# A change to a kernel

A Trainium2 kernel in raw Bass. Each change is traced through the code before it is run; then its result is given, and at the end why.

## The inputs

From the reference program:

~~~python
D_MODEL = 1024
BATCH = 1
SEQ = 256
DEPTH = 2
GRID_W = 64
CTX_LEN = 256
N_HEADS = 8
N_KV_HEADS = 2
HEAD_DIM = 128
Q_PER_KV = N_HEADS // N_KV_HEADS
ROPE_THETA = 10000.0
Q_BLOCK = 128
GLA_HEADS = 4
GLA_DK = D_MODEL // 2 // GLA_HEADS
GLA_DV = D_MODEL // GLA_HEADS
GLA_RANK = 16
GLA_TAU = 16.0
GLA_CHUNK = 64
CONV_CH = D_MODEL
CONV_WIDTH = 31
D_FF = -(-8 * D_MODEL // (3 * 256)) * 256
ALPHA = (2.0 * DEPTH) ** 0.25
BETA = (8.0 * DEPTH) ** -0.25
NORM_EPS = 1e-6
ATT_Q = N_HEADS * HEAD_DIM
ATT_KV = N_KV_HEADS * HEAD_DIM
GLA_K = GLA_HEADS * GLA_DK
GLA_V = GLA_HEADS * GLA_DV
N_BRANCH = 3
MEM_SPLITS = (ATT_KV, ATT_KV, GLA_K, GLA_V, 2 * GLA_RANK)
REST_SPLITS = (ATT_Q, GLA_K, GLA_V, 2 * CONV_CH, N_BRANCH * D_MODEL)
MEM_COLS = sum(MEM_SPLITS)
IN_COLS = MEM_COLS + sum(REST_SPLITS)
HEAD_DIM_2 = 64
FOX_HEADS = 4
NSA_HEADS = 8
NSA_KV_GROUPS = 2
DIL_HEADS = 4
MIX_WIDTH = (FOX_HEADS + NSA_HEADS + DIL_HEADS) * HEAD_DIM_2
ROPE_THETA_2 = 500000.0
def setup_inputs(seed=0):
    out = dict(first_inputs(seed))
    for name, value in second_inputs(seed + 1).items():
        if name != "x":
            out[name + "_2"] = value
    return out
def setup_inputs(seed=0):
    import zlib
    import numpy as np
    out = dict(_drawn_inputs(seed))
    spreads = {}
    factors = {'ctx': 3.836,
     'c_ctx': 3.323,
     'b_ada': 3.673,
     'q_norm': 39.428,
     'k_norm': 42.207,
     'gla_w_a2': 8.0,
     'gla_b_a': 5.391,
     'gla_norm': 60.843,
     'conv_b_dw': 8.0,
     'conv_ln_g': 31.841,
     'conv_ln_b': 28.435,
     'b_nsa_gate_2': 8.0,
     'cmp_pos_k_2': 4.086,
     'conv_b_2': 4.732}
    for name, (base, spread) in spreads.items():
        noise = np.random.default_rng([zlib.crc32(name.encode()), seed]).standard_normal(out[name].shape)
        drawn = base * np.exp(spread * noise) if base else spread * noise
        out[name] = jnp.asarray(drawn.astype(out[name].dtype))
    for name, factor in factors.items():
        out[name] = (out[name] * factor).astype(out[name].dtype)
    return out
~~~

## The kernel

This version passes the check below. Parts that the changes do not touch are left out, as marked.

~~~python
from contextlib import ExitStack
import numpy as np
import concourse.bass as bass
from concourse import mybir
ALU = mybir.AluOpType
ACT = mybir.ActivationFunctionType
AXX = mybir.AxisListType.X
F32 = mybir.dt.float32
F32R = mybir.dt.float32r
BF16 = mybir.dt.bfloat16
I32 = mybir.dt.int32
P = 128
# ... lines 13 to 15 left out
NSLOT = 6
# ... lines 17 to 36 left out
    def up(self, *label):
        self.n += self.step
        self.at[label] = self.n
        return self.sem, self.step
    def also(self, *label):
        self.at[label] = self.n
    def to(self, *label):
        return self.sem, (self.at[label] if self.final else self.at.get(label, 1))
# ... lines 45 to 47 left out
    def wait_ge(self, sem, value):
        if self.reached.get(sem, 0) < value:
            self.reached[sem] = value
            self.engine.wait_ge(sem, value)
# ... lines 52 to 67 left out
def of(t, at=0, n=512):
    if len(t.shape) == 3:
        return lambda k, c: t[:, k, c]
    return lambda k, c: t[:, at + n * k + c.start:at + n * k + c.stop]
def among(*tiles):
    return lambda k, c: tiles[k][:, c]
def program(nc, A, out):
    with ExitStack() as ctx:
# ... lines 76 to 83 left out
        HT, at_ht = placed("HT", [P, 8, 512])
        MG, at_mg = placed("MG", [P, 8, 512])
# ... lines 86 to 88 left out
        CM = sb("CM", [P, 8, P])
        Z, at_z = placed("Z", [P, 7168])
        CG = Z[:, 0:5120]
        LGX = Z[:, 5120:7168].rearrange("p (k n) -> p k n", k=4)
        RINGL = over("RINGL", [P, NSLOT, 1024], at_ring)
        HTR = over("HTR", [P, 8, 512], at_ht)
        HTH = over("HTH", [P, 8, 512], at_z)
        ZR = over("ZR", [P, 7168], at_z)
        WH1 = over("WH1", [P, 3, 1024], at_z + 4 * 4096)
        MGR = over("MGR", [P, 8, 512], at_mg)
# ... lines 99 to 101 left out
        ARR = over("ARR", [P, 20480], at_ar)
        ROPE = sb("ROPE", [P, 2, 256])
        COL = sb("COL", [P, NCOL + 4])
        MOD = sb("MOD", [P, 2, 48, 2])
# ... lines 106 to 113 left out
        ONES, M1024, M256, M128, IDENT, R1, R2, _ = (CM[:, i, :] for i in range(8))
        EPS_COL = COL[:, NCOL:NCOL + 1]
        XA, CA, BOTH = slice(0, 256), slice(256, 512), slice(0, 512)
        X = XA
        SEQS = ((0, XA), (1, CA))
        def cols_of(l):
            return BOTH if l == 0 else XA
# ... lines 121 to 130 left out
        sums_in, masks_in, rope_in = (signal(n, 16) for n in ("sums_in", "masks_in", "rope_in"))
        wa_in, cvw_in, cg_in, pos_in, w2_in = (signal(n, 16) for n in ("wa_in", "cvw_in", "cg_in", "pos_in", "w2_in"))
        block_in = [signal(f"block_in{i}", 16) for i in range(NSLOT)]
        out_done = signal("out_done", 16)
        p_block, p_ada, p_norm, p_gla, p_att, p_mix = (
            signal(n) for n in ("pe_block", "pe_ada", "pe_norm", "pe_gla", "pe_att", "pe_mix"))
        a_upper, a_ada, a_norm, a_gla, a_att, a_merge, a_ffn, a_mix = (
            signal(n) for n in ("act_upper", "act_ada", "act_norm", "act_gla", "act_att", "act_merge", "act_ffn",
                                "act_mix"))
        d_ada, d_norm, d_gla, d_att, d_conv, d_merge, d_ffn, d_mix = (
            signal(n) for n in ("dve_ada", "dve_norm", "dve_gla", "dve_att", "dve_conv", "dve_merge", "dve_ffn",
                                "dve_mix"))
        g_lower, g_ht, g_norm = signal("pool_lower"), signal("pool_ht"), signal("pool_norm")
        RINGS = {"WH0": WH0, "WH1": WH1, "WH2": WH2}
        blocks, phases, splits = [], [], []
        bank_of, stage_block = {}, {}
# ... lines 147 to 156 left out
        LGS = [LGX, view(12288, 4, 512)]
# ... lines 158 to 174 left out
        LU = [ARR[:, 16384 + 512 * i:16896 + 512 * i].rearrange("p (k n) -> p k n", k=4) for i in range(2)]
        LL = [ZR[:, 5120:7168].rearrange("p (k n) -> p k n", k=4),
# ... lines 177 to 183 left out
        MXC, NMC, DEN, REC = (SM[:, 64 + 16 * i:80 + 16 * i] for i in range(4))
# ... lines 185 to 188 left out
        HA = (of(ARR), of(HTR))
        HB = (of(HTH), of(HTR))
        HN = (of(HTH2), of(HTR))
        QP = (of(ARR, 8192), of(ARR, 4096))
        YS = [[Z[:, 512 * i:512 * i + 512] for i in range(5)] + [WA[:, 0, :], RS[:, 1, :], RS[:, 2, :]],
              [AR[:, 4352 + 512 * i:4608 + 512 * i] for i in range(4)] + [ROWS[:, 256 * i:256 * i + 256] for i in range(4)]]
        YS_FIRST = ROPE[:, :, :].rearrange("p s n -> p (s n)")
        ZS = [XT[:, :, 0:512], XT[:, :, 256:512]]
        TAP_SUM = banks[7]
# ... lines 198 to 204 stand in the diff
        RTMP = [AR[:, 16384 + 512 * i:16896 + 512 * i] for i in range(2)]
        QK = view(0, 16, 256)
        VX = AR[:, 4096:5632].rearrange("p (t h n) -> p t h n", t=2, h=6)
# ... lines 208 to 233 left out
        MX, NMX, DN, RC = (SM[:, 32 + 48 * i:80 + 48 * i].rearrange("p (u q) -> p u q", q=2) for i in range(4))
# ... lines 235 to 240 left out
        UNITS = [("fox", h % 2, h // 2, 2 + h // 2, h // 2, h // 2, None, ONE) for h in range(4)]
# ... lines 242 to 258 left out
        def norm_parts(nid, cols):
            return ((0, XA), (1, CA)) if nid == ("m", 1, 1) else ((1, cols),)
        def part(nid, k, p):
            return (*nid, k) if p else (*nid, k, "x")
        def gla_heads(l):
            return [(l, seq, h) for seq in ((1, 0) if l == 0 else (0,)) for h in range(4)]
# ... lines 265 to 268 left out
        def tensor(e):
# ... lines 270 to 308 left out
            def project(name, l, ct, src, ready, cols, until, kt_total=8, order=range(8)):
                n_cols = cols.stop - cols.start
                o = take(name, l, ct, until=until)[:, 0:n_cols]
                hi, lo = src
# ... lines 313 to 325 left out
            def group(l, items, src, ready, cols):
                hi, lo = src
                work = []
                for name, ct, until in items:
                    o = take(name, l, ct, until=until)[:, 0:cols.stop - cols.start]
                    work.append((name, ct, o, *load(A[name][l, ct, :, 0:1024], 1024, lower=False)))
                for k in range(8):
                    pe.wait_ge(*ready(k))
                    for name, ct, o, n, up, low in work:
                        mm(o, up[:, k * P:k * P + P], hi(k, cols), k == 0, False)
                        mm(o, up[:, k * P:k * P + P], lo(k, cols), False, False)
                for name, ct, o, n, up, low in work:
                    pe.wait_ge(*g_lower.to(n))
                    for k in range(8):
                        t = mm(o, low[:, k * P:k * P + P], hi(k, cols), False, k == 7)
                    t.then_inc(*p_block.up(n))
                    p_block.also(name, l, ct)
                    stage_block[name, l, ct] = n
            def project_tok(name, l, g, tiles, width, per, src, ready, until, after=lambda q: None):
                os_ = [take(name, l, g, t, until=until(t)) for t in tiles]
                hi, lo = src
# ... lines 347 to 360 left out
            def ada_rows(a):
# ... lines 362 to 364 left out
                for q in range(4):
                    n, w, _ = load(A["w_ada"][l, 4 * g + q, :, :], 1024, False)
# ... lines 367 to 377 left out
            def fill(n):
                for _ in range(n):
                    a, lo, hi = ada_at
                    if a < hi:
                        if a - 2 >= lo:
                            ada_turn(a - 2)
                        ada_rows(a)
                        ada_at[0] += 1
# ... lines 386 to 429 left out
            def gla_projections(l, ready):
                qcols = cols_of(l)
                hi, lo = HA
# ... lines 433 to 575 left out
            def att_projections(l, ready):
                items = att_items(l)
                def raw(i):
                    name, ct, _, cols, _ = items[i]
# ... lines 580 to 592 left out
                    out_of_strips(o, RSA[i % 4], n).then_inc(*p_att.up("scale", l, i))
# ... lines 594 to 640 left out
            def merge(l, branch, name, src, ready_h, ready, beside=None):
                cols = cols_of(l)
                for ct in range(8):
                    project("w_gates", l, 8 * branch + ct, HB, ready_h, cols, (a_merge, "gate", l, branch, ct))
                    project(name, l, ct, src, ready, cols, (d_merge, "y", l, branch, ct))
                    if beside is not None:
                        next(beside, None)
# ... lines 648 to 678 left out
            for l in range(DEPTH):
# ... lines 680 to 702 left out
                fill(1)
                if not last:
                    attend(l, "c", 256, 256, 2)
                    fill(1)
                attend(l, "x", 0, 0, 4)
                merge(l, 0, "w_att_o", QP, h2, lambda k: d_merge.to("qp", l, "x", k))
                fill(1)
                for ct in range(8):
                    project("w_r", l, ct, HB, h2, cols, (a_merge, "r", l, ct))
                norms = conv_norm(l)
                merge(l, 1, "w_gla_o", OP, h2, lambda k: d_merge.to("op", l, k), norms)
                for _ in norms:
                    pass
# ... lines 716 to 722 stand in the diff
                layernorm(("p", l, 1), XT, lambda k: pe.wait_ge(*d_merge.to("res", l, "w_out", k)), cols)
                layernorm(("m", l, 2), XT, lambda k: pe.wait_ge(*a_norm.to("post", l, 1, k)), cols)
                h3 = lambda k: g_norm.to("lo", "m", l, 2, k)
                group(l, (("w_ff_gate", 0, (a_ffn, "gate", l, 0)), ("w_ff_up", 0, (d_ffn, "ff", l, 0)),
                          ("w_ff_gate", 1, (a_ffn, "gate", l, 1))), HB, h3, cols)
                for j in range(1, NFF):
                    if j > 1:
                        project("w_ff_gate", l, j, HB, h3, cols, (a_ffn, "gate", l, j))
                    project("w_ff_up", l, j, HB, h3, cols, (d_ffn, "ff", l, j))
                    if j % 4 == 3:
                        fill(1)
                for ct in range(8):
                    residual(l, "w_ff_down", ct, FP, lambda k: d_ffn.to("lo", l, k), NFF)
                layernorm(("p", l, 2), XT, lambda k: pe.wait_ge(*d_merge.to("res", l, "w_ff_down", k)), cols)
                if not last:
                    fill_all()
                    ring("WH0")
                    layernorm(("m", l + 1, 1), XT, lambda k: pe.wait_ge(*a_norm.to("post", l, 2, k)), BOTH)
# ... lines 741 to 807 left out
            def compress_hidden(l, a, half):
# ... lines 809 to 812 left out
                for c in (2 * half, 2 * half + 1):
                    n, w, _ = load(A["w_cmp"][l, 4 * a + c], 1024, False)
# ... lines 815 to 858 left out
            def attention2(l, h):
                def weigh(u):
                    kind, par, q, k, v, o_, br, _ = UNITS[u]
# ... lines 862 to 948 left out
        def scalar(e):
# ... lines 950 to 952 left out
            def uppers(n):
                while up_at[0] < min(n + 1, up_end[0]):
                    b = up_at[0]
                    up_at[0] += 1
                    _, width, name, j, before = blocks[b]
# ... lines 958 to 975 left out
            def copy(out_, in_, f=ACT.Copy, bias=0.0, scale=1.0):
                return e.activation(out_, in_, f, bias=bias, scale=scale)
# ... lines 978 to 982 left out
            def fill(n):
                for _ in range(n):
                    a, lo, hi = ada_at
                    if a < hi:
                        if a - 1 >= lo:
                            ada_row(a - 1)
                        ada_at[0] += 1
# ... lines 990 to 995 left out
            def layernorm(nid, dst, cols, done, then=None):
# ... lines 997 to 999 left out
                copy(MEAN[:, 0:n // 4], ps("means", *nid)[:, 0:n // 4]).then_inc(*a_norm.up("mean", *nid))
                fill(1)
                for h in range(4):
                    ks = slice(2 * h, 2 * h + 2)
                    act.wait_ge(*d_norm.to("sub", *nid, h))
                    copy(SQN[:, ks, 0:n], dst[:, ks, cols], ACT.Square).then_inc(*a_norm.up("sq", *nid, h))
                fill(1)
                act.wait_ge(*p_norm.to("var", *nid))
                root(RSTD[:, 0:n // 4], ps("var", *nid)[:, 0:n // 4], done).then_inc(*a_norm.up("sd", *nid))
                if then is not None:
                    then()
            def modulate(nid, cols, shift, scale, upper, done, then):
                l = nid[1]
                if nid == ("m", 0, 1):
                    layernorm(nid, HT, cols, done)
                    fill_all()
                    then()
# ... lines 1017 to 1032 stand in the diff
                for k in range(8):
                    act.wait_ge(*d_norm.to("mul", *nid, k))
                    copy(XT[:, k, cols], XT[:, k, cols], ACT.Identity, col(f"ln{i}_b", l, k),
                         col(f"ln{i}_g", l, k)).then_inc(*a_norm.up("post", l, i, k))
            def gla_gates(l, seq, tile):
                for d in range(2):
                    act.wait_ge(*p_gla.to("z", l, seq, tile, d))
                    if tile:
                        act.wait_ge(*d_gla.to("lg", l, seq, 0, d))
                    elif seq == 0:
                        act.wait_ge(*d_gla.to("lg", l, 1, 1, d))
                    else:
                        act.wait_ge(*d_merge.to("glu", l, 6 + d))
                    copy(G2[d], ps("z", l, seq, tile, d), ACT.Abs).then_inc(*a_gla.up("abs", l, seq, tile, d))
                for d in range(2):
                    act.wait_ge(*a_gla.to("abs", l, seq, tile, d))
                    copy(G2[d], G2[d], ACT.Exp, scale=-1.0).then_inc(*a_gla.up("gexp", l, seq, tile, d))
# ... lines 1050 to 1052 left out
            def gla_projections(l):
                qcols = cols_of(l)
                product("glr", l)
                copy(GLRT[0:32, :], ps("glr", l)[0:32, :]).then_inc(*a_gla.up("glr", l))
                for ct in range(4):
# ... lines 1058 to 1063 stand in the diff
                    product("w_vg", l, g)
                    for t in range(4):
                        copy(VG[:, t, g * 512:g * 512 + 512], ps("w_vg", l, g, t)).then_inc(*a_gla.up("vg", l, g, t))
                    gla_gates(l, 1 - g, 1)
# ... lines 1068 to 1075 stand in the diff
                    copy(KW[:, 2 * d + tile, :], ps("decay", l, d, tile), ACT.Exp, scale=1.0 / 16).then_inc(
                        *a_gla.up("decay", l, d, tile))
                    product("w_qg", l, ct)
                    copy(QG[:, ct, qcols], ps("w_qg", l, ct)[:, 0:qcols.stop], scale=SCALE1).then_inc(
# ... lines 1080 to 1096 stand in the diff
                        for i in range(2):
                            act.wait_ge(*p_gla.to("sums", *heads[n], i))
                            if n:
                                act.wait_ge(*p_gla.to("cross", *heads[n - 1]))
                                act.wait_ge(*d_gla.to("qst", *heads[n - 1]))
                            copy(XE[:, 4 * i:4 * i + 4, :], ps("sums", *heads[n], i).rearrange("p (k n) -> p k n", k=4),
                                 ACT.Exp, scale=1.0 / 16).then_inc(*a_gla.up("sums", *heads[n], i))
                    for c in range(4):
                        act.wait_ge(*p_gla.to("level", l, u, c))
                        if u >= 2:
                            act.wait_ge(*p_gla.to("gram", l, u - 2))
                        copy(MGF[:, 1792 * tile + c * 448:1792 * tile + c * 448 + 448],
# ... lines 1109 to 1115 stand in the diff
                        act.wait_ge(*g_ht.to(l))
                        act.wait_ge(*p_gla.to("value", l, seq, h))
# ... lines 1118 to 1124 stand in the diff
                        gla_root(l, 1)
                    if i < units:
                        levels(i)
                    if i == units:
# ... lines 1129 to 1131 left out
                    if l == 0 and i == 8:
                        fill(1)
                    if l == 0 and i == 11:
                        gla_squares(l, 1)
            def gla_squares(l, seq):
                act.wait_ge(*p_gla.to("value", l, seq, 3))
# ... lines 1138 to 1146 left out
            def att_projections(l):
                items = att_items(l)
                def raw(i):
                    name, ct, dst, cols, _ = items[i]
# ... lines 1151 to 1175 left out
            def attend(l, who, q0, nk):
                n = nk * P
                def weigh(u):
# ... lines 1179 to 1182 left out
                    e.activation(SQ[u % 5][:, 0:n], ps("score", l, who, u)[:, 0:n], ACT.Exp, bias=NMC[:, c],
                                 scale=SCALE1, accum_out=DEN[:, c]).then_inc(*a_att.up("exp", l, who, u))
# ... lines 1185 to 1192 left out
                def values(u):
                    if u % 2:
                        h = u // 2
                        act.wait_ge(*p_att.to("av", l, who, h))
                        copy(QP[0](h, slice(q0, q0 + 256)), ps("av", l, who, h)[:, 0:256]).then_inc(
                            *a_att.up("av", l, who, h))
                pipe([weigh, lambda u: None, lambda u: None, turn_over, values], 16)
            def glu(l):
                n = cols_of(l).stop
                for ct in range(8):
                    product("w_glu", l, 8 + ct)
                    if ct >= 2:
# ... lines 1205 to 1210 stand in the diff
                    product("w_gates", l, 8 * branch + ct)
                    ahead(name, l, ct)
                    if ct >= 2:
                        act.wait_ge(*d_merge.to("sum", l, branch, ct - 2))
                    elif branch == 0:
                        act.wait_ge(*p_att.to("turn", l, "x", 15))
                    else:
                        act.wait_ge(*d_merge.to(*[None, ("og", l, 7), ("sum", l, 1, 7)][branch]))
                    copy(TMP[ct % 2][:, 0:n], ps("w_gates", l, 8 * branch + ct)[:, 0:n], ACT.Sigmoid).then_inc(
# ... lines 1220 to 1225 stand in the diff
                act.wait_ge(*p_block.to("w_att_o", l, 7))
                for ct in range(8):
                    product("w_r", l, ct)
                    act.wait_ge(*d_merge.to(*(("og", l, ct - 2) if ct >= 2 else ("sum", l, 0, 7))))
                    copy(TMP[ct % 2][:, 0:n], ps("w_r", l, ct)[:, 0:n], ACT.Silu).then_inc(*a_merge.up("r", l, ct))
                    act.wait_ge(*d_merge.to("og", l, ct))
                    copy(OP[0](ct, cols), OG[:, ct, cols]).then_inc(*a_merge.up("op", l, ct))
            def conv_norm(l):
                cols = cols_of(l)
                n = cols.stop
                yield
                yield
                act.wait_ge(*p_norm.to("cmeans", l))
                copy(MEAN[:, 0:n // 4], ps("cmeans", l)[:, 0:n // 4]).then_inc(*a_merge.up("cmean", l))
# ... lines 1240 to 1277 left out
                        copy(FTMP[j % 3][:, 0:n], ps("w_ff_gate", l, j)[:, 0:n], ACT.Silu).then_inc(
                            *a_ffn.up("gate", l, j))
# ... lines 1280 to 1290 left out
            def exact(l, lo, hi):
                copy(ZR[:, lo:hi], CG[:, lo:hi]).then_inc(*a_gla.up("exact", l, lo))
# ... lines 1293 to 1297 left out
            for l in range(DEPTH):
# ... lines 1299 to 1310 left out
                def next_inputs():
                    phase(2 * l + 1)
                    act.wait_ge(*g_ht.to(l))
                    for k in LATE_FIRST[0:6]:
                        copy(HB[0](k, BOTH), HT[:, k, BOTH]).then_inc(*a_norm.up("hi", "h", l, k))
                gla_outputs(l, next_inputs)
                act.wait_ge(*d_gla.to("gram", l, 2 * len(gla_heads(l)) - 1))
                for k in LATE_FIRST[6:8]:
                    copy(HB[0](k, BOTH), HT[:, k, BOTH]).then_inc(*a_norm.up("hi", "h", l, k))
                fill(1)
                att_projections(l)
                fill(1)
                if not last:
                    attend(l, "c", 256, 2)
                    fill(1)
                attend(l, "x", 0, 4)
                merge(l, 0, "w_att_o")
                fill(1)
                gated(l)
                norms = conv_norm(l)
                merge(l, 1, "w_gla_o", norms)
                for _ in norms:
# ... lines 1333 to 1343 stand in the diff
                post(l, 1, cols, d_conv.to("cmul", l, 7))
                modulate(("m", l, 2), cols, 3, 4, HB[0], d_norm.to("mul", "p", l, 1, 7),
                         lambda: uppers(stage_block["w_ff_gate", l, 1]))
                ffn(l)
                residual(l, "w_ff_down", 5)
                if last:
                    post(l, 2, cols, d_norm.to("mul", "m", l, 2, 7), lambda: phase(4))
                else:
                    post(l, 2, cols, d_norm.to("mul", "m", l, 2, 7))
                    fill_all()
                    modulate(("m", 1, 1), BOTH, 0, 1, HA[0], d_norm.to("mul", "p", 0, 2, 7), lambda: phase(2))
            def normed(nid, then):
                l, i = nid
                for k in range(8):
                    if l == 0 and i == 1:
                        act.wait_ge(*a_norm.to("post", 1, 2, k))
# ... lines 1360 to 1421 left out
            def attention2(l):
                def weigh(u):
# ... lines 1424 to 1426 left out
                    for qt, w in HALVES:
                        t = e.activation(PQ[u % 4][:, w], ps("w2", l, u)[:, w], ACT.Exp, bias=NMX[:, u, qt:qt + 1],
                                         scale=SCALE2, accum_out=DN[:, u, qt:qt + 1])
# ... lines 1430 to 1436 left out
                def values(u):
                    kind, par, q, k, v, o_, br, _ = UNITS[u]
# ... lines 1439 to 1443 left out
                def upper(u):
                    kind, par, q, k, v, o_, br, _ = UNITS[u]
                    if par and kind != "win":
                        act.wait_ge(*(d_mix if kind == "sel" else a_mix).to("mix", l, u))
                        copy(MP2[0](o_, X), MIX[:, o_, :]).then_inc(*a_mix.up("mp", l, o_))
# ... lines 1449 to 1496 left out
                    copy(conv_tile(j), ps("w_up", l, j)[:, 0:256], ACT.Identity, col("conv_b_2", l, j),
                         CVW[:, 88 + j:89 + j]).then_inc(*a_ffn.up("conv", l, j))
# ... lines 1499 to 1517 left out
        def vector(e):
            dve = Waits(e)
            ada_at = [0, 0, 0]
            def tt(out_, a, b, op):
                return e.tensor_tensor(out_, a, b, op)
# ... lines 1523 to 1538 left out
            def fill(n):
                for _ in range(n):
                    a, lo, hi = ada_at
                    if a < hi:
                        if a - 2 >= lo:
                            ada_mod(a - 2)
                        ada_at[0] += 1
# ... lines 1546 to 1567 left out
            def lowers(nid, full, upper, lower, cols, order=range(8)):
                for k in order:
                    dve.wait_ge(*a_norm.to("hi", *nid, k))
                    tt(lower(k, cols), full[:, k, cols], upper(k, cols), ALU.subtract).then_inc(
                        *d_norm.up("lo", *nid, k))
            def modulate(nid, cols, shift, scale):
                l = nid[1]
                def affine(p, c, k):
                    if c.start == XA.start:
                        dve.wait_ge(*d_ada.to("one", 12 * l + 2 * scale + 1))
                        dve.wait_ge(*d_norm.to("mul", *part(nid, k, p)))
                        ts(HT[:, k, XA], HT[:, k, XA], MOD[:, l, 8 * scale + k, 0:1], MOD[:, l, 8 * shift + k, 0:1],
                           ALU.mult, ALU.add).then_inc(*d_norm.up("aff", *nid, k))
# ... lines 1581 to 1585 left out
                else:
                    layernorm(nid, XT, HT, cols, affine)
            def gla_gates(l, seq, tile):
                for d in range(2):
                    dve.wait_ge(*a_gla.to("gln", l, seq, tile, d))
                    stt(LGS[seq][:, 2 * tile + d, :], ps("z", l, seq, tile, d), 0.0, G2[d], ALU.min,
                        ALU.subtract).then_inc(*d_gla.up("lg", l, seq, tile, d))
            def gla_weigh(l, d, tile):
                w = KW[:, 2 * d + tile, :]
# ... lines 1595 to 1612 stand in the diff
                    e.tensor_copy(SM[:, 32:33], XE[:, 0, 127:128])
                    e.tensor_copy(SM[:, 33:34], XE[:, 5, 0:1]).then_inc(*d_gla.up("ends", *heads[n]))
                    dve.wait_ge(*d_gla.to("ends", *heads[n]))
                    for tile in range(2):
# ... lines 1617 to 1621 left out
                    t.then_inc(*d_gla.up("xe", *heads[n]))
                    if heads[n][1] == 0:
                        dve.wait_ge(*d_gla.to("xe", *heads[n]))
                        if n >= 2:
                            dve.wait_ge(*p_gla.to("value", *heads[n - 2]))
# ... lines 1627 to 1629 left out
                        ts(qst[:, 1, 0:128], XE[:, 1, :], SM[:, 33:34], None, ALU.mult).then_inc(
                            *d_gla.up("qst", *heads[n]))
                    else:
                        d_gla.also("qst", *heads[n])
                def levels(u):
# ... lines 1635 to 1637 left out
                    q, k = qk(n, tile)
                    ex = EX[tile]
                    dve.wait_ge(*a_gla.to("level", l, u, 1))
                    tt(ex[:, 0:7, :], ex[:, 0:7, :], bc(q, 1, 7), ALU.mult)
# ... lines 1642 to 1648 stand in the diff
                    if n >= 2:
                        dve.wait_ge(*p_gla.to("value", *heads[n - 2]))
                    o = ps("cross", *heads[n])
                    e.tensor_copy(at[:, 0, 128:256], o[:, 0:128])
                    e.tensor_copy(at[:, 1, 0:128], o[:, 128:256]).then_inc(*d_gla.up("cross", *heads[n]))
                def grams(u):
# ... lines 1655 to 1659 left out
                    dve.wait_ge(*p_gla.to("gram", l, u))
                    tt(dst, b2[:, 384:512], DIAG2, ALU.mult).then_inc(*d_gla.up("diag", l, u))
                    for i in range(7):
                        src = (b1 if i < 4 else b2)[:, (i % 4) * P:(i % 4) * P + P]
# ... lines 1664 to 1670 stand in the diff
                        gla_scaled(l, 1)
                    if i < units:
                        levels(i)
                    if i:
                        grams(i - 1)
                    if 0 < i < units:
                        beside(side, 1 + l)
                    if l == 0 and i == 8:
                        fill(1)
                    if l == 0 and i == 13:
                        gla_reciprocal(l, 1)
            def gla_reciprocal(l, seq):
                dve.wait_ge(*a_gla.to("gsd", l, seq))
                e.reciprocal(GRS[seq], GRS[seq]).then_inc(*d_gla.up("grstd", l, seq))
            def gla_scaled(l, seq):
                for h in range(4):
                    dve.wait_ge(*p_gla.to("gscale", l, seq, h // 2))
# ... lines 1688 to 1692 left out
            def att_projections(l, side):
# ... lines 1694 to 1698 left out
                def scale(i):
                    _, _, dst, cols, g = items[i]
# ... lines 1701 to 1725 left out
            def attend(l, who, q0, nk):
# ... lines 1727 to 1734 left out
                def scale(u):
# ... lines 1736 to 1784 left out
            def glu(l, side):
                n = cols_of(l).stop
                for ct in range(8):
                    first = l == 0 and ct == 5
                    dve.wait_ge(*a_merge.to("glu", l, ct))
                    tt(YS_FIRST if first else YS[l][ct], ps("w_glu", l, ct)[:, 0:n], G2[ct % 2][:, 0:n],
                       ALU.mult).then_inc(*d_merge.up("glu", l, ct))
                    if not first:
                        d_merge.also("y", l, ct)
                    if ct:
                        beside(side, 6 if l else 9)
            def gates(l, side):
                n = ((34, 9, 10, 9), (40, 11, 12, 11))[l]
                for i in range(4):
                    beside(side, n[i])
                    gla_gates(l, 1 - i // 2, i % 2)
                    if i == 0:
                        fill(1)
                if l == 0:
                    dve.wait_ge(*p_gla.to("z", l, 0, 1, 1))
                    dve.wait_ge(*d_merge.to("glu", l, 5))
                    e.tensor_copy(YS[0][5], YS_FIRST).then_inc(*d_merge.up("y", l, 5))
# ... lines 1807 to 1814 stand in the diff
                for ct in range(8):
                    m, tp = MG[:, ct, cols], TMP[ct % 2][:, 0:n]
                    y = ps(name, l, ct)[:, 0:n]
                    if side is not None:
                        beside(side, n_side)
                    dve.wait_ge(*a_merge.to("gate", l, branch, ct))
                    dve.wait_ge(*p_block.to(name, l, ct))
                    if branch == 0:
                        tt(m, tp, y, ALU.mult).then_inc(*d_merge.up("y", l, branch, ct))
                    else:
                        tt(tp, tp, y, ALU.mult).then_inc(*d_merge.up("y", l, branch, ct))
# ... lines 1826 to 1831 stand in the diff
                for ct in range(8):
                    beside(side, 3)
                    o = OG[:, ct, cols]
                    dve.wait_ge(*a_merge.to("r", l, ct))
                    tt(o, o, TMP[ct % 2][:, 0:n], ALU.mult).then_inc(*d_merge.up("og", l, ct))
                    dve.wait_ge(*a_merge.to("op", l, ct))
                    tt(OP[1](ct, cols), o, OP[0](ct, cols), ALU.subtract).then_inc(*d_merge.up("op", l, ct))
            def conv_norm(l):
                cols = cols_of(l)
                n = cols.stop
                yield True
                yield True
# ... lines 1844 to 1846 left out
                for h in range(4):
                    z = ZS[l][:, 2 * h:2 * h + 2, 0:n]
                    tt(z, z, mean, ALU.subtract).then_inc(*d_conv.up("csub", l, h))
# ... lines 1850 to 1930 left out
            for l in range(DEPTH):
# ... lines 1932 to 1937 left out
                side = taps(l)
# ... lines 1939 to 1941 left out
                if l == 0:
                    dve.wait_ge(*masks_in.to("all"))
# ... lines 1944 to 1947 left out
                fill(1)
                if not last:
                    attend(l, "c", 256, 2)
                    fill(1)
                attend(l, "x", 0, 4)
                merge(l, 0, "w_att_o", side, 6)
                fill(1)
                gated(l, side)
                beside(side, 1000)
                norms = conv_norm(l)
                merge(l, 1, "w_gla_o", norms, 1)
                beside(norms, 1000)
# ... lines 1960 to 1968 stand in the diff
                layernorm(("p", l, 1), XT, XT, cols)
                modulate(("m", l, 2), cols, 3, 4)
                ffn(l, tables() if last else None)
                residual(l, "w_ff_down")
                layernorm(("p", l, 2), XT, XT, cols)
                if not last:
                    fill_all()
                    modulate(("m", 1, 1), BOTH, 0, 1)
            def normed(nid, name):
                l, i = nid
                dve.wait_ge(*a_norm.to("rsd", *nid))
                r = RSTD[:, 0:64]
                e.reciprocal(r, r).then_inc(*d_norm.up("rrstd", *nid))
                r = ps("rrstd", *nid)[:, 0:256]
                dve.wait_ge(*p_norm.to("rrstd", *nid))
                for k in range(8):
                    stt(HT[:, k, X], XT[:, k, X], col(name, l, k), r, ALU.mult, ALU.mult).then_inc(
# ... lines 1986 to 2048 left out
            def attention2(l):
# ... lines 2050 to 2057 left out
                def scale(u):
                    kind, par, q, k, v, o, br, _ = UNITS[u]
# ... lines 2060 to 2082 left out
                def values(u):
                    kind, par, q, k, v, o_, br, _ = UNITS[u]
# ... lines 2085 to 2090 left out
                def lower(u):
                    kind, par, q, k, v, o_, br, _ = UNITS[u]
                    if par and kind != "win":
                        dve.wait_ge(*a_mix.to("mp", l, o_))
                        tt(MP2[1](o_, X), MIX[:, o_, :], MP2[0](o_, X), ALU.subtract).then_inc(*d_mix.up("mp", l, o_))
# ... lines 2096 to 2128 left out
                    tp, b = conv_tile(j), ps("w_up", l, j)
# ... lines 2130 to 2156 left out
        def gpsimd(e):
            pool = Waits(e)
            low_at = [0]
            def lowers(n):
                while low_at[0] < n:
                    b = low_at[0]
                    low_at[0] += 1
                    _, width, name, j, _ = blocks[b]
                    if name is None:
                        continue
                    pool.wait_ge(*a_upper.to(b))
# ... lines 2168 to 2179 stand in the diff
                    e.tensor_tensor(HN[1](k, X), HT[:, k, X], HN[0](k, X), ALU.subtract).then_inc(
# ... lines 2181 to 2199 stand in the diff
            sp = Waits(e)
            load_at = [0]
            def loads(n):
                while load_at[0] < n:
                    b = load_at[0]
                    load_at[0] += 1
                    i = b % NSLOT
                    if b >= NSLOT:
                        sp.wait_ge(*p_block.to(b - NSLOT))
                    e.dma_start(RING[:, i, 0:blocks[b][1]], blocks[b][0]).then_inc(*block_in[i].up(b))
            e.dma_start(CM[:, :, :], A["cm"]).then_inc(*const_in.up("cm"))
            e.dma_start(COL[:, :], A["cols"]).then_inc(*const_in.up("cols"))
            e.dma_start(SM[:, 0:16], A["cc"]).then_inc(*const_in.up("all"))
            e.dma_start(XT[:, :, 0:256], A["x"]).then_inc(*x_in.up("x"))
            e.dma_start(XT[:, :, 256:512], A["ctx"]).then_inc(*x_in.up("all"))
            loads(19)
# ... lines 2216 to 2222 stand in the diff
            e.dma_start(CG[:, 0:3072], A["cg"][:, 0:3072]).then_inc(*masks_in.up("all"))
            loads(stage_block["w_conv_o", 0, 4])
            sp.wait_ge(*d_conv.to("cp", 0, 7))
            e.dma_start(XT[:, :, 0:256], A["x"]).then_inc(*x_again.up("x"))
            e.dma_start(XT[:, :, 256:512], A["ctx"]).then_inc(*x_again.up("all"))
            loads(stage_block["w_ff_gate", 0, 0])
# ... lines 2229 to 2231 left out
            loads(stage_block["w_glu", 1, 4])
            sp.wait_ge(*p_block.to("w_ff_down", 0, 7))
            e.dma_start(CG[:, :], A["cg"]).then_inc(*cg_in.up(0))
            loads(stage_block["w_ff_gate", 1, 2])
            sp.wait_ge(*a_norm.to("hi", "m", 1, 2, 7))
            e.dma_start(AR[:, 256:512].bitcast(I32), A["pos"].partition_broadcast(P)).then_inc(*pos_in.up("all"))
            loads(stage_block["w_ff_down", 1, 7] + NSLOT)
            sp.wait_ge(*p_block.to("w_ff_down", 1, 7))
# ... lines 2240 to 2303 left out
def shape_constants_2():
# ... lines 2305 to 2313 left out
    parts = ((0, 0), (128, 0), (128, 128))
# ... lines 2315 to 2346 left out
def arrange(inp):
# ... lines 2348 to 2361 left out
    cut = lambda lo, n: w[:, :, lo:lo + n]
# ... lines 2363 to 2385 left out
    kc, vc, ks, vs, kw, vw = kv
# ... lines 2387 to 2427 left out
~~~

## The check

Each version is built for the chip and then run in the instruction-level simulator with its race detector on. The run must end, and the outputs must be finite and agree with the reference within bounds. A version can fail by a data race, a semaphore race, a deadlock, NaN or inf, wrong values, a read of memory that it has not written, or a refusal by the build. The simulator fills memory that was never written with NaN and refuses most reads of bytes that still belong to an earlier tile.

## Change 1, to the kernel above

~~~diff
--- before.py
+++ after.py
@@ -198,7 +198,7 @@
         TAPS = (15, *range(15), *range(16, 31))
         OP = (of(ARR, 4096), of(ARR, 0))
         CP = (of(ARR, 8192), of(ARR, 12800))
-        MP = (of(HTR), of(MGR))
+        MP = (of(ARR), of(MGR))
         FP = (among(*[ARR[:, 11264 + 512 * i:11776 + 512 * i] for i in (0, 1, 5, 6, 7, 8, 9, 12, 13, 14, 15, 16, 17)],
                     *[MGR[:, k, :] for k in range(8)], RSR[:, 1, :]), of(ARR))
         FTMP = [AR[:, 12288 + 512 * i:12800 + 512 * i] for i in range(3)]
@@ -716,7 +716,9 @@
                 if l == 0:
                     fill_all()
                 merge(l, 2, "w_conv_o", CP, h2, lambda k: d_conv.to("cp", l, k))
-                for ct in range(8):
+                group(l, [("w_out", ct, (a_merge, "res", l, "w_out", ct)) for ct in range(3)], MP,
+                      lambda k: d_merge.to("mp", l, k), cols)
+                for ct in range(3, 8):
                     residual(l, "w_out", ct, MP, lambda k: d_merge.to("mp", l, k), 8)
                 if not last:
                     ada_at[:] = 12, 12, 24
@@ -1017,16 +1019,19 @@
                 else:
                     layernorm(nid, HT, cols, done, then)
                 act.wait_ge(*d_ada.to("one", 12 * l + 2 * scale + 1))
-                for p, c in norm_parts(nid, cols):
-                    for k in range(8):
-                        if c.stop == CA.stop:
-                            act.wait_ge(*d_norm.to("mul", *part(nid, k, p)))
-                            copy(HT[:, k, CA], HT[:, k, CA], ACT.Identity, MOD[:, l, 8 * shift + k, 1:2],
-                                 MOD[:, l, 8 * scale + k, 1:2]).then_inc(*a_norm.up("aff", *nid, k))
-                            act.wait_ge(*a_norm.to("aff", *nid, k))
-                        if c.start == XA.start:
-                            act.wait_ge(*d_norm.to("aff", *nid, k))
-                        copy(upper(k, c), HT[:, k, c]).then_inc(*a_norm.up("hi", *part(nid, k, p)))
+                p, c = norm_parts(nid, cols)[0]
+                for k in range(8):
+                    modulate_tile(nid, p, c, k, shift, scale, upper)
+            def modulate_tile(nid, p, c, k, shift, scale, upper):
+                l = nid[1]
+                if c.stop == CA.stop:
+                    act.wait_ge(*d_norm.to("mul", *part(nid, k, p)))
+                    copy(HT[:, k, CA], HT[:, k, CA], ACT.Identity, MOD[:, l, 8 * shift + k, 1:2],
+                         MOD[:, l, 8 * scale + k, 1:2]).then_inc(*a_norm.up("aff", *nid, k))
+                    act.wait_ge(*a_norm.to("aff", *nid, k))
+                if c.start == XA.start:
+                    act.wait_ge(*d_norm.to("aff", *nid, k))
+                copy(upper(k, c), HT[:, k, c]).then_inc(*a_norm.up("hi", *part(nid, k, p)))
             def post(l, i, cols, done, then=None):
                 nid = ("p", l, i)
                 layernorm(nid, XT, cols, done, then)
@@ -1058,6 +1063,8 @@
                     product("w_kg", l, ct)
                     copy(KG[:, ct, :], ps("w_kg", l, ct)).then_inc(*a_gla.up("kg", l, ct))
                 fill(1)
+                act.wait_ge(*(cg_in.to(0) if l else sums_in.to("all")))
+                exact(l, 3072, 5120)
                 for g in range(2):
                     uppers(stage_block["w_vg", l, g])
                     gla_gates(l, 1 - g, 0)
@@ -1068,8 +1075,6 @@
                 for tile in range(2):
                     act.wait_ge(*p_gla.to("kgt", l, tile))
                     copy(KGT[:, tile, :], ps("kgt", l, tile)).then_inc(*a_gla.up("kgt", l, tile))
-                act.wait_ge(*(cg_in.to(0) if l else sums_in.to("all")))
-                exact(l, 3072, 5120)
                 for ct in range(4):
                     d, tile = ct // 2, ct % 2
                     act.wait_ge(*p_gla.to("decay", l, d, tile))
@@ -1080,17 +1085,19 @@
                         *a_gla.up("qg", l, ct))
             def gla_states(l):
                 fill(1)
+                act.wait_ge(*d_gla.to("kw", l, 1, 1))
+                log_upper(l, 0)
                 for h in range(4):
                     act.wait_ge(*p_gla.to("state", l, h))
                     copy(ST[:, 2 * h:2 * h + 2, :], ps("state", l, h).rearrange("p (d n) -> p d n", d=2)).then_inc(
                         *a_gla.up("state", l, h))
+            def log_upper(l, n):
+                l, seq, h = gla_heads(l)[n]
+                if n >= 2:
+                    act.wait_ge(*p_gla.to("level", l, 2 * n - 3, 3))
+                copy(LU[n % 2], LGS[seq][:, :, h * P:h * P + P]).then_inc(*a_gla.up("lu", l, seq, h))
             def gla_outputs(l, after_levels):
                 heads = gla_heads(l)
-                def log_upper(n):
-                    l, seq, h = heads[n]
-                    if n >= 2:
-                        act.wait_ge(*p_gla.to("level", l, 2 * n - 3, 3))
-                    copy(LU[n % 2], LGS[seq][:, :, h * P:h * P + P]).then_inc(*a_gla.up("lu", *heads[n]))
                 def levels(u):
                     n, tile = u // 2, u % 2
                     if tile == 0:
@@ -1109,7 +1116,7 @@
                              ps("level", u, c, l)[:, 0:448], ACT.Exp, scale=1.0 / 16).then_inc(
                                  *a_gla.up("level", l, u, c))
                     if tile == 0 and n + 1 < len(heads):
-                        log_upper(n + 1)
+                        log_upper(l, n + 1)
                 def values(u):
                     if u % 2:
                         l, seq, h = heads[u // 2]
@@ -1118,7 +1125,6 @@
                         copy(OG[:, 2 * h:2 * h + 2, 256 * seq:256 * seq + 256],
                              ps("value", l, seq, h).rearrange("p (k n) -> p k n", k=2)).then_inc(
                                  *a_gla.up("value", l, seq, h))
-                log_upper(0)
                 units = 2 * len(heads)
                 for i in range(units + 2):
                     if l == 0 and i == 13:
@@ -1205,6 +1211,8 @@
                         act.wait_ge(*d_merge.to("glu", l, ct - 2))
                     copy(G2[ct % 2][:, 0:n], ps("w_glu", l, 8 + ct)[:, 0:n], ACT.Sigmoid).then_inc(
                         *a_merge.up("glu", l, ct))
+                    if l:
+                        modulate_tile(("m", l, 1), 1, CA, ct, 0, 1, HA[0])
             def merge(l, branch, name, side=None):
                 n = cols_of(l).stop
                 for ct in range(8):
@@ -1220,6 +1228,16 @@
                         *a_merge.up("gate", l, branch, ct))
                     if side is not None:
                         next(side, None)
+                if branch == 2:
+                    for _ in side:
+                        pass
+            def merged(l):
+                cols = cols_of(l)
+                act.wait_ge(*p_block.to("w_gla_o", l, 7))
+                for k in range(8):
+                    yield
+                    act.wait_ge(*d_merge.to("sum", l, 2, k))
+                    copy(MP[0](k, cols), MG[:, k, cols]).then_inc(*a_merge.up("mp", l, k))
             def gated(l):
                 cols = cols_of(l)
                 n = cols.stop
@@ -1333,11 +1351,7 @@
                     pass
                 if l == 0:
                     fill_all()
-                merge(l, 2, "w_conv_o")
-                act.wait_ge(*p_block.to("w_conv_o", l, 7))
-                act.wait_ge(*d_merge.to("sum", l, 2, 7))
-                for k in range(8):
-                    copy(MP[0](k, cols), MG[:, k, cols]).then_inc(*a_merge.up("mp", l, k))
+                merge(l, 2, "w_conv_o", merged(l))
                 residual(l, "w_out", 2)
                 if not last:
                     ada_at[:] = 12, 12, 24
@@ -1595,18 +1609,17 @@
                 dve.wait_ge(*a_gla.to("kgt", l, 1))
                 dve.wait_ge(*a_gla.to("decay", l, d, tile))
                 tt(w, w, KGT[:, tile, :], ALU.mult).then_inc(*d_gla.up("kw", l, d, tile))
+            def log_lower(l, n):
+                l, seq, h = gla_heads(l)[n]
+                c = slice(h * P, h * P + P)
+                dve.wait_ge(*a_gla.to("lu", l, seq, h))
+                tt(LL[seq][:, :, c], LGS[seq][:, :, c], LU[n % 2], ALU.subtract).then_inc(*d_gla.up("ll", l, seq, h))
             def gla_outputs(l, side):
                 heads = gla_heads(l)
                 def qk(n, tile):
                     l, seq, h = heads[n]
                     c = slice(256 * seq + tile * P, 256 * seq + tile * P + P)
                     return QG[:, h, c], KG[:, h, c]
-                def log_lower(n):
-                    l, seq, h = heads[n]
-                    c = slice(h * P, h * P + P)
-                    dve.wait_ge(*a_gla.to("lu", *heads[n]))
-                    tt(LL[seq][:, :, c], LGS[seq][:, :, c], LU[n % 2], ALU.subtract).then_inc(
-                        *d_gla.up("ll", *heads[n]))
                 def weights(n):
                     qst = QSTB[n % 2]
                     dve.wait_ge(*a_gla.to("sums", *heads[n], 1))
@@ -1642,7 +1655,7 @@
                     dve.wait_ge(*a_gla.to("level", l, u, 3))
                     tt(ex[:, 7:14, :], ex[:, 7:14, :], bc(k, 1, 7), ALU.mult).then_inc(*d_gla.up("exk", l, u))
                     if tile == 0 and n + 1 < len(heads):
-                        log_lower(n + 1)
+                        log_lower(l, n + 1)
                 def cross(n):
                     at = ATB[n % 2]
                     dve.wait_ge(*p_gla.to("cross", *heads[n]))
@@ -1664,7 +1677,6 @@
                         dve.wait_ge(*d_gla.to(*(("pred", l, u, i - 1) if i else ("diag", l, u))))
                         e.copy_predicated(dst, LM[:, i, :].bitcast(I32), src).then_inc(*d_gla.up("pred", l, u, i))
                     d_gla.also("gram", l, u)
-                log_lower(0)
                 units = 2 * len(heads)
                 for i in range(units + 1):
                     if l == 0 and i == 15:
@@ -1807,8 +1819,9 @@
                 for i in range(4):
                     beside(side, 4 if l else 6)
                     gla_weigh(l, i // 2, i % 2)
+                fill(1)
+                log_lower(l, 0)
                 beside(side, 2 if l else 155 - 63 - sum(n) - 24)
-                fill(1)
             def merge(l, branch, name, side=None, n_side=0):
                 cols = cols_of(l)
                 n = cols.stop
@@ -1826,6 +1839,14 @@
                         dve.wait_ge(*d_merge.to("y", l, branch, ct))
                         tt(m, m, tp, ALU.add).then_inc(*d_merge.up("sum", l, branch, ct))
                     d_merge.also("sum", l, branch, ct)
+                    if branch == 2 and ct:
+                        merged(l, ct - 1)
+                if branch == 2:
+                    merged(l, 7)
+            def merged(l, k):
+                cols = cols_of(l)
+                dve.wait_ge(*a_merge.to("mp", l, k))
+                tt(MP[1](k, cols), MG[:, k, cols], MP[0](k, cols), ALU.subtract).then_inc(*d_merge.up("mp", l, k))
             def gated(l, side):
                 cols = cols_of(l)
                 n = cols.stop
@@ -1960,9 +1981,6 @@
                 if l == 0:
                     fill_all()
                 merge(l, 2, "w_conv_o")
-                for k in range(8):
-                    dve.wait_ge(*a_merge.to("mp", l, k))
-                    tt(MP[1](k, cols), MG[:, k, cols], MP[0](k, cols), ALU.subtract).then_inc(*d_merge.up("mp", l, k))
                 residual(l, "w_out")
                 if not last:
                     ada_at[:] = 12, 12, 24
@@ -2168,12 +2186,10 @@
                     i = b % NSLOT
                     e.tensor_tensor(RINGL[:, i, 0:width], RING[:, i, 0:width], RINGS[name][:, j, 0:width],
                                     ALU.subtract).then_inc(*g_lower.up(b))
-            def norm_lowers(nid, cols, upper, lower):
-                for p, c in norm_parts(nid, cols):
-                    for k in range(8):
-                        pool.wait_ge(*a_norm.to("hi", *part(nid, k, p)))
-                        e.tensor_tensor(lower(k, c), HT[:, k, c], upper(k, c), ALU.subtract).then_inc(
-                            *g_norm.up("lo", *part(nid, k, p)))
+            def norm_lower(nid, p, c, k, upper, lower):
+                pool.wait_ge(*a_norm.to("hi", *part(nid, k, p)))
+                e.tensor_tensor(lower(k, c), HT[:, k, c], upper(k, c), ALU.subtract).then_inc(
+                    *g_norm.up("lo", *part(nid, k, p)))
             def rms_lowers(l, i):
                 for k in range(8):
                     pool.wait_ge(*a_norm.to("nhi", l, i, k))
@@ -2181,19 +2197,26 @@
                         *g_norm.up("nlo", l, i, k))
             pool.wait_ge(*const_in.to("all"))
             for l in range(DEPTH):
-                lowers(stage_block["w_glu", l, 1] + 1)
-                norm_lowers(("m", l, 1), BOTH, *HA)
+                lowers(stage_block["w_glu", l, 0] + 1)
+                parts = norm_parts(("m", l, 1), BOTH)
+                for k in range(8):
+                    norm_lower(("m", l, 1), *parts[0], k, *HA)
+                if l:
+                    for k in range(8):
+                        lowers(stage_block["w_glu", l, min(k + 2, 7)] + 1)
+                        norm_lower(("m", l, 1), *parts[1], k, *HA)
                 lowers(stage_block["gla", l])
                 pool.wait_ge(*p_block.to("w_qg", l, 3))
                 for k in range(8):
                     t = e.tensor_tensor(HT[:, k, :], ARR[:, 512 * k:512 * k + 512], HTR[:, k, :], ALU.add)
                 t.then_inc(*g_ht.up(l))
-                lowers(stage_block["w_ff_gate", l, 1] + 1)
-                norm_lowers(("m", l, 2), cols_of(l), *HB)
+                lowers(stage_block["w_ff_gate", l, 0] + 1)
+                for k in range(8):
+                    norm_lower(("m", l, 2), 1, cols_of(l), k, *HB)
             for l in range(DEPTH):
                 lowers(stage_block["w_t1", l, 0] + 1)
                 rms_lowers(l, 1)
-                lowers(stage_block["w_up", l, 1] + 1)
+                lowers(stage_block["w_up", l, 0] + 1)
                 rms_lowers(l, 2)
             lowers(len(blocks))
         def sync(e):
@@ -2216,7 +2239,7 @@
             e.dma_start(CVW[:, :], A["cvw"][0]).then_inc(*cvw_in.up(0))
             e.dma_start(WA[0:33, :, :], A["wa"][0]).then_inc(*wa_in.up(0))
             e.dma_start(CG[:, 3072:5120], A["cg"][:, 3072:5120]).then_inc(*sums_in.up("all"))
-            loads(stage_block["w_qg", 0, 3] + 1)
+            loads(stage_block["w_qg", 0, 3] + NSLOT)
             sp.wait_ge(*d_merge.to("y", 0, 5))
             e.dma_start(ROPE[:, :, :], A["rope1"]).then_inc(*rope_in.up("all"))
             sp.wait_ge(*d_conv.to("tap", 0, 4))
~~~

### Trace

1. The hunks in order:
   - `MP` hi moves from HTR to ARR[0:4096].
   - PE: `w_out` 0..2 become a `group`, and 3..7 stay `residual`.
   - ACT `modulate` handles only the first part; `modulate_tile` does one tile.
   - ACT `exact(l, 3072, 5120)` moves ahead of `w_vg`.
   - `log_upper(0)` moves into `gla_states` behind `d_gla kw 1 1`.
   - ACT `glu` for l=1 emits the CA tiles of ("m",1,1).
   - ACT and DVE `merged` split `mp` tile by tile inside branch 2.
   - DVE `log_lower(0)` moves to the end of `gates`, after `fill(1)`.
   - Pool: `norm_lower` goes per tile, with smaller `lowers` bounds.
   - SP: `loads(w_qg 0 3 + NSLOT)` instead of `+ 1`.

2. `MP` in ARR. Who else holds ARR[0:4096] at branch 2? `OP = (of(ARR, 4096), of(ARR, 0))`, so OP lo lies there and PE reads it in `w_gla_o`. `merged` starts with `act.wait_ge(*p_block.to("w_gla_o", l, 7))`; PE matmuls complete in program order, so all those reads are over. CP begins at 8192. FP lo, `of(ARR)`, overwrites MP hi in the ffn, but ffn inputs need `layernorm(("p", l, 1)...)`, which waits on `res w_out k` for all eight tiles. HTR is now free of MP; HB lo there is still read by the branch-2 gates, which removes the need for the old `w_conv_o 7` wait. Its bytes are next written by the DVE `layernorm` of ("m",l,2), after the post norm. Closed.

3. ACT/DVE `merged`: can the two block each other? ACT trips:
   - ct=0: gate 0, then `next` runs the `w_gla_o` wait and stops at the first yield.
   - ct=1: gate 1, then waits sum 0, copies mp 0.
   - ct=4: gate 4, then sum 3, mp 3.
   - ct=7: gate 7, sum 6, mp 6; the closing `for _ in side` waits sum 7 and gives mp 7.

   DVE trips:
   - ct=0: sum 0.
   - ct=1: gate 1, sum 1, then waits mp 0, which needs only sum 0.
   - ct=7: sum 7, mp 6; then `merged(l, 7)`.

   ACT gate ct asks `sum ct-2`, and DVE reaches sum ct-2 before waiting on anything later than mp ct-3 in that stretch. The weight block for y ct-1 was prepared by `ahead(name, l, ct-1)` before ACT waits on sum ct-1. No cycle. MGR overwrites MG in place on DVE after mp k was copied, and PE reads after `d_merge mp k`. Each semaphore keeps one incrementing engine, so label counts follow program order.

4. PE `group` on `w_out`. It loads each block with `lower=False`, then waits `g_lower` itself; shape `A[name][l, ct, :, 0:1024]` with eight k tiles matches residual's 8. Its untils are `a_merge "res" l "w_out" ct`; the body of `residual` on ACT is left out, but the label form agrees with `d_merge "res", l, "w_out", k`. Three banks are taken; each take waits for the prior occupant's release.
   Does ACT supply three uppers before it blocks on `w_out` 0? WH1 has three slots, so the three blocks can coexist: the third replaces `w_conv_o` 7, which does not depend on the group. The lookahead inside `product` is left out (lines 958 to 975). The printed `uppers` accepts any block up to `up_end`, and `ahead` is called after every gate. No printed line shows a block; this remains the least certain point.

5. CA tiles in l=1 `glu`. Labels: `part(nid, k, 1)` is (*nid, k), the same as before. MOD columns use shift 0 and scale 1, the values given to `modulate(("m", 1, 1), BOTH, 0, 1, ...)`; the `one` wait was taken by ACT earlier. Does l=1 glu read CA? `cols_of(1)` is XA, so no. Writes land in ARR[512k+256 : 512k+512] below 4096; `YS[1]` begins at 4352. `ZS[1]` uses XT CA columns, whereas ACT reads HT. Pool HT addition still comes after `p_block w_qg 3`, behind consumption of HA. Closed.

6. Pool for l=1: parts[0] first, then for k=0 `lowers(w_glu 2 + 1)` followed by `hi` CA 0; for k=5 and above the bound is w_glu 7. ACT tile k follows product(w_glu 8+k), whose lower is within blocks ahead of w_glu k+2 in an interleaved order. ACT never waits on `g_norm`, and PE's glu uses part "x". The loop always advances. For w_ff, lowers stop at gate 0, then the norm, then up 0 and gate 1; `group` needs the norm's lo before any `g_lower` wait, so the smaller bound suits it. The w_up bound shrinks in the same direction: the blocks it postpones are not needed for the norm to be produced.

7. `exact` earlier. It copies Z[3072:5120] in place, with `sums_in` or `cg_in` waited first. At l=0 the sums DMA follows `loads(19)`, whose last load needs block 12; glu's sixteen blocks precede `w_kg`, so that is past. At l=1 the CG DMA follows `loads(w_glu 1 4)`, also past. `YS[0]` in Z ends at 2560. WH1 overlaps Z from 4096, but `phase(2 * l + 1)` comes only in `next_inputs`. Closed.

8. Early `log_upper`/`log_lower`. LU[0] is ARR[16384:16896], and the new wait `kw 1 1` follows every DVE read of KGT in `gla_weigh`. KW's placement is left out. Does LL in place over LGS hurt decay? LL[0] is ZR[5120:7168], the same bytes as LGX. `kw d tile` waits `a_gla decay d tile`, which waits `p_gla decay`; after four of these on DVE the PE decay reads are complete. DVE `fill(1)` precedes `log_lower`, and ACT `fill(1)` precedes `log_upper`: same order on both. The state copies come after LU and need kw anyway. No cycle.

9. SP: loads up to w_qg 3 + 5 require p_block of w_qg 3 minus one before the ROPE DMA. Those PE blocks belong to the gla projections and do not read ROPE; rope and masks are consumed afterwards. Blocks prefetched are bounded by six slots with their `p_block` wait. Only a delay.

10. Weighing: the riskiest new access is MP hi over OP lo, closed by the `p_block w_gla_o 7` wait, and the riskiest new ordering is the `w_out` group's need for three uppers, whose deciding line is hidden but which the three-slot ring permits. No fault follows from the printed lines; the version is expected to pass.

Verdict before the run: it passes the check (chance of passing: 80 in 100).

### Result

The version deadlocked.

~~~text
DeadlockException: Deadlock detected!
simulate(): machine quiescent with 64 timeline(s) still parked — deadlock:
  core 0 I-20100: parked on SemWait { wait: SyncWait { sync_type: semaphore, id: 118, ant_name: Some("pe_block"), wait_mode: sem_ge_imm, wait_value: Some(289), wait_reg: None }, receive_overhead_ns: 4 }
  core 0 I-24686: parked on SemWait { wait: SyncWait { sync_type: semaphore, id: 129, ant_name: Some("act_merge"), wait_mode: sem_ge_imm, wait_value: Some(102), wait_reg: None }, receive_overhead_ns: 7 }
  core 0 I-28106: parked on SemWait { wait: SyncWait { sync_type: semaphore, id: 126, ant_name: Some("act_norm"), wait_mode: sem_ge_imm, wait_value: Some(110), wait_reg: None }, receive_overhead_ns: 35 }
[cut]
~~~

## Trying a fix

The message, cut after three waits, fits a cycle in layer 1's `glu`. Printed `act_norm` increments make 94 before the CA tiles; eight `aff`/`hi` pairs reach 110, the `hi` of CA tile 7, which Pool awaits in `norm_lower`. ACT emits that after `product("w_glu", 1, 15)`, likely the `pe_block` 289 wait. DVE then likely waits at `act_merge` 102 for `glu` 7. Column 15 likely follows column 7, as the alternating group order suggests. The added `min(k + 2, 7)` therefore stops Pool one block short: PE lacks the lower of column 15, ACT lacks the product, Pool lacks tile 7. Pool must lower column 15 before awaiting tile 7; raising only the bound keeps the tile-by-tile split. The other shortened bounds precede norms needing no later block.

~~~diff
--- before.py
+++ after.py
@@ -2204,5 +2204,5 @@
                 if l:
                     for k in range(8):
-                        lowers(stage_block["w_glu", l, min(k + 2, 7)] + 1)
+                        lowers(stage_block["w_glu", l, k + 2 if k < 6 else 15] + 1)
                         norm_lower(("m", l, 1), *parts[1], k, *HA)
                 lowers(stage_block["gla", l])
~~~

From k = 6 Pool lowers column 15 before awaiting the CA tile, so PE can finish it and ACT can reach tile 7. Pool may now wait for that block's upper first, but ACT never awaits a CA lower, and PE needs CA lowers only after `glu`, so no new cycle appears. No space or count changes. The remaining risk is a race later in layer 1, in parts this stop kept from running. Chance of passing: 77 in 100.

The patched version passed the check.

The pass confirms that lowering column 15 before Pool waits for tile 7 cures the fault; the patched version was not run on a chip. Only k=7 needs it: the wait for `act_norm` 110 shows that Pool got past tile 6 under the old bound. Raising the bound at k=6 too holds tile 6's lower behind column 15's, an order that the fault did not call for. Nothing else of the change is lost. The readings of `act_merge` 102 and `pe_block` 289 rest on left-out lines, but that column 15 follows column 7 does not: DVE's printed `glu` settles it.

## Why change 1 failed

The rule comes from the code: a cycle of waits never ends. The Trainium skill's page on debugging hangs lists an unsatisfiable set of semaphore waits as a cause, so a chip would hang too; not run.

The order of the columns follows from DVE `glu`. It reads `ps("w_glu", l, ct)` after waiting only for `a_merge "glu"`, which follows `product("w_glu", l, 8 + ct)`, so block ct must come before block 8+ct.

Before the change, ACT emitted every `hi` of both parts in `modulate`, ahead of its `glu`. Pool's waits in `norm_lowers` thus depended on no later `w_glu` block.

The trace in hindsight. Step 6 went wrong. It noted that "for k=5 and above the bound is w_glu 7", yet held that the lower "is within blocks ahead of w_glu k+2 in an interleaved order" and closed with "The loop always advances".

That cover held through k=6. The last trip was not run: at k=7 the bound is still `w_glu` 7, while `hi` 7 needs block 15, and the exclusive bound in `lowers` leaves that block out.

Step 6's "ACT never waits on `g_norm`" settles nothing, because ACT waits on Pool through PE's `p_block`. Step 10 consequently named the `w_out` group as the riskiest ordering; the message gives no evidence of a fault there, and the patched version keeps that group. Its "No fault follows from the printed lines" is false as well: the clamped bound, the exclusive `while low_at[0] < n` and the place of `modulate_tile` after `product("w_glu", l, 8 + ct)` are all printed.

To carry over. When a change interleaves a producer's preparation of weight blocks with waits on tiles that a consumer emits between those blocks, run every trip, above all the last ones, where a `min` clamps the bound, and check that the block consumed before each awaited tile lies inside the exclusive bound.
